# A change to a kernel

A Trainium2 kernel in raw Bass. Each change is traced through the code before it is run; then its result is given, and at the end why.

## The inputs

From the reference program:

~~~python
D_MODEL = 1024
BATCH = 1
SEQ = 256
DEPTH = 1
GLA_HEADS = 4
GLA_DK = D_MODEL // 16
GLA_DV = D_MODEL // 8
GLA_LOWRANK = 16
GLA_TAU = 16.0
GLA_CHUNK = 64
MOBA_HEADS = 4
MOBA_DH = 128
MOBA_BLOCK = 256
MOBA_TOPK = 3
MOBA_QCHUNK = 32
NUM_BUCKETS = 32
MAX_DISTANCE = 128
MAX_EXACT = NUM_BUCKETS // 2
D_FF = 2816
FFN_RES = 0.5
EPS = 1e-6
N_MOD = 9
GLA_QK_W = GLA_HEADS * GLA_DK
GLA_V_W = GLA_HEADS * GLA_DV
MOBA_W = MOBA_HEADS * MOBA_DH
IN_SIZES = (GLA_QK_W, GLA_QK_W, GLA_V_W, GLA_LOWRANK, GLA_V_W, MOBA_W, MOBA_W, MOBA_W, D_MODEL, D_MODEL)
IN_WIDTH = sum(IN_SIZES)
DEPTH_2 = 2
HEAD_DIM = 64
CONV_CH = 256
CONV_WIDTH = 3
HGRN_HEADS = 4
HGRN_DK = 64
HGRN_DV = 64
HGRN_QK = HGRN_HEADS * HGRN_DK
HGRN_WIDTH = HGRN_HEADS * HGRN_DV
CHUNK = 64
FOX_HEADS = 8
FOX_WIDTH = FOX_HEADS * HEAD_DIM
Q_BLOCK = 128
MIX_WIDTH = CONV_CH + HGRN_WIDTH + FOX_WIDTH
MIX_IN = sum(MIX_IN_SIZES)
MASK_VALUE = -1e30
_drawn_inputs = setup_inputs
def setup_inputs(seed=0):
    out = dict(first_inputs(seed))
    for name, value in second_inputs(seed + 1).items():
        if name != "x":
            out[name + "_2"] = value
    return out
def setup_inputs(seed=0):
    import zlib
    import numpy as np
    out = dict(_drawn_inputs(seed))
    spreads = {}
    factors = {'b_ada': 4.005,
     'norm_ff1': 4.383,
     'norm_mix': 2.799,
     'b_gla_lr': 5.848,
     'gla_norm': 6.442,
     'norm_ff2': 4.536,
     'ffn1_norm_2': 3.597,
     'hgrn_out_gain_2': 8.0,
     'fox_q_gain_2': 8.0,
     'fox_k_gain_2': 8.0,
     'ffn2_norm_2': 5.39}
    for name, (base, spread) in spreads.items():
        noise = np.random.default_rng([zlib.crc32(name.encode()), seed]).standard_normal(out[name].shape)
        drawn = base * np.exp(spread * noise) if base else spread * noise
        out[name] = __import__('jax').numpy.asarray(drawn.astype(out[name].dtype))
    for name, factor in factors.items():
        out[name] = (out[name] * factor).astype(out[name].dtype)
    return out
~~~

## The kernel

This version passes the check below. Parts that the changes do not touch are left out, as marked.

~~~python
from contextlib import ExitStack
import concourse.bass as bass
from concourse import mybir
import numpy as np
F32 = mybir.dt.float32
F32R = mybir.dt.float32r
U8 = mybir.dt.uint8
ALU = mybir.AluOpType
ACT = mybir.ActivationFunctionType
AX_X = mybir.AxisListType.X
P = 128
T = 256
TT = T // P
# ... lines 14 to 69 left out
def att_slot(m, s, side):
    if m == 0:
        return s - ATT_FIRST[m] if side else None
    return 2 * (s - ATT_FIRST[m]) + side - 1
# ... lines 74 to 79 left out
def count_units():
    n = 0
    names = sorted(FIRST, key=FIRST.get)
# ... lines 83 to 96 left out
def shape_constants():
# ... lines 98 to 113 left out
    key, query = i[:, None], i[None, :]
    for n, s in enumerate(LEVELS[1:]):
        if s:
            m[:, n] = (key // (2 * s) == query // (2 * s)) & (key % (2 * s) < s) & (query % (2 * s) >= s)
        else:
            m[:, n] = key == query
    return c, m.reshape(P, -1), by_distance
def build(nc, a, out):
    with ExitStack() as ctx:
        ctx.enter_context(nc.allow_non_contiguous_dma(reason="two vectors of a few elements"))
        def sb(name, shape, dt=F32):
            return ctx.enter_context(nc.sbuf_tensor(name, shape, dt))
        def sem(name):
            return ctx.enter_context(nc.semaphore(name))
# ... lines 128 to 166 left out
        rstd = sb("rstd", [P, T + TT])
# ... lines 168 to 210 left out
        lv = sb("lv", [P, TT, 512])
# ... lines 212 to 216 left out
        av = sb("av", [P, TT, 512])
# ... lines 218 to 235 left out
        psum = [ctx.enter_context(nc.psum_tensor(f"bank{i}", [P, 512], F32)) for i in range(2)]
        wide = ctx.enter_context(nc.psum_tensor("wide", [P, 1024], F32))
# ... lines 238 to 241 left out
        def bank_pair(t):
            return (accs, wide)[t % 2][:].rearrange("p (a c) -> p a c", a=2)
# ... lines 244 to 251 left out
        def keyed(hd):
            if hd % 2:
                return qz[:, hd], ak_odd[:, hd // 2]
            return qz[0:65, hd], ak_even[hd // 4][0:65, hd // 2 % 2]
# ... lines 256 to 309 left out
        xqk_ready, level_ready, level_taken = sem("xqk_ready"), sem("level_ready"), sem("level_taken")
# ... lines 311 to 386 left out
        def later_half(tile, s):
            return tile.rearrange("p (n b s) -> p n b s", b=2, s=s)[:, :, 1]
# ... lines 389 to 392 left out
        def out_bank(part, tt):
            if part == 0:
                return wide[:, tt * 512:(tt + 1) * 512]
            if part == 3:
                return acc[(UNIT["down5"] + 6) % 2][:, tt * T:(tt + 1) * T]
            return ((ps_score, ps_turn), (ps_stat, ps_mod))[part - 1][tt]
# ... lines 399 to 422 left out
        def _(sp):
# ... lines 424 to 460 left out
            def gate_rows(m):
                sp.wait_ge(negc_ready, m)
                sp.wait_ge(aq_free, m)
                for hd in range(8):
                    row = ak_odd[0:1, hd // 2] if hd % 2 else ak_even[hd // 4][64:65, hd // 2 % 2]
                    sp.dma_start(row, negc[hd:hd + 1]).then_inc(gates_in, 16)
# ... lines 467 to 497 left out
            staged = u[:].rearrange("p k t -> p (k t)").rearrange("p (a d) -> p a d", a=TT)
            for part, ks in enumerate(OUT_PARTS):
                c = slice(ks[0] * P, (ks[-1] + 1) * P)
# ... lines 501 to 504 left out
        def _(pool):
# ... lines 506 to 533 left out
            def level_scale(m, l):
# ... lines 535 to 540 left out
                if l >= 2:
                    pool.wait_ge(level_ready, m * len(LEVELS) + l - 1)
                nc.gpsimd.tensor_tensor(xl, halves(lk, s)[0], dl, ALU.mult)
                nc.gpsimd.tensor_tensor(xr, halves(lq, s)[1], dr, ALU.mult).then_inc(xqk_ready, 1)
            def conv(m):
# ... lines 546 to 548 left out
                def tap(w, hp):
                    at = B_CONV + 6 * (m - 1) + 2 * w + hp
                    return vec_b[:, at:at + 1]
                for hp in range(2):
                    link(nc.gpsimd.tensor_scalar(y[:, hp], x_[:, hp], tap(2, hp), 1.0, ALU.mult, ALU.mult))
                for w, back in ((1, 1), (0, 2)):
                    for hp in range(2):
                        link(nc.gpsimd.tensor_scalar(tmp[:, hp], x_[:, hp], tap(w, hp), 1.0, ALU.mult, ALU.mult))
# ... lines 557 to 597 left out
        def _(act):
# ... lines 599 to 610 left out
            def root_of_mean(name):
                i = STATS.index(name)
                act.wait_ge(stat, i + 1 + (i > 2))
                w = T if i < 3 else T + TT
# ... lines 615 to 646 left out
            def ffn(i):
# ... lines 648 to 684 left out
                if i == 5:
                    staged = u[:].rearrange("p k t -> p (k t)").rearrange("p (a d) -> p a d", a=TT)
                    for part, ks in enumerate(OUT_PARTS):
                        act.wait_ge(out_turned, part + 1)
                        for tt in range(TT):
                            ins = nc.scalar.copy(staged[:, tt, ks[0] * P:(ks[-1] + 1) * P],
                                                 out_bank(part, tt)[:, 0:len(ks) * P])
# ... lines 692 to 711 left out
            def lin_root(m, xs, w):
                act.wait_ge(lin_stat, m + 1)
                link(nc.scalar.activation(xs, wide[:, 0:w * T].rearrange("p (k t) -> p k t", t=T), ACT.Ln, bias=eps[:],
# ... lines 715 to 725 left out
            def mixer(m):
# ... lines 727 to 733 left out
                for s in range(steps):
# ... lines 735 to 738 left out
                    if s == (LIN_FIRST[m] - 1 if m else 1):
# ... lines 740 to 751 left out
                        if m:
                            for hp in range(2):
                                j = 2 * (m - 1) + hp
                                ins = nc.scalar.activation(gat[:, 14 + hp], gat[:, 12 + hp], ACT.Ln, bias=1.0,
# ... lines 756 to 780 left out
                    for side in range(2):
                        att_exp(m, att_slot(m, s, side))
                        if side == 0 and s == LIN_OUT[m] + (m == 0):
# ... lines 784 to 826 left out
            act.dma_start(u[:].rearrange("p k t -> p (k t)").rearrange("p (a d) -> p a d", a=TT),
# ... lines 828 to 832 left out
            for k in range(KD):
                act.wait_ge(x_turned, k + 1)
                at = wide[:, k % 2 * 512:k % 2 * 512 + T]
# ... lines 836 to 865 left out
        def _(dve):
# ... lines 867 to 872 left out
            def split_lo_half(n, side):
                if n >= len(COLS):
                    return
                c = slice(side * COLS[n] // 2, (side + 1) * COLS[n] // 2)
# ... lines 877 to 879 left out
                if side:
# ... lines 881 to 1138 left out
            def log_gates(m):
# ... lines 1140 to 1145 left out
                for hp in range(2):
                    for tt in range(TT):
                        v = la[:, hp, tt * P:(tt + 1) * P]
                        ins = nc.vector.tensor_tensor_scan(bcum[:, hp, tt * P:(tt + 1) * P], v, v, 0.0, ALU.add, ALU.bypass)
# ... lines 1150 to 1153 left out
            def keys(m):
                dve.wait_ge(kexp_out, m)
                for hp in range(2):
                    j = 2 * (m - 1) + hp
                    nc.vector.tensor_scalar(lk[:, hp], lk[:, hp], lb[:, 4 + j:5 + j], None, ALU.mult
# ... lines 1159 to 1165 left out
            def level_take(m, l):
                dve.wait_ge(level_ready, m * len(LEVELS) + l + 1)
                if m == 0 and l == 1:
                    dve.wait_ge(intra_clear, 1)
                if l == 0:
                    ins = nc.vector.tensor_copy(cross[:], wide[:].rearrange("p (a b c) -> p a b c", b=2, c=P)[:, :, 0])
                elif LEVELS[l]:
                    s_ = LEVELS[l]
                    where = later_half(level_mask[:, l - 1], s_).unsqueeze(1).to_broadcast([P, 4, P // (2 * s_), s_])
                    for j in range(2):
                        into = intra[:, 4 * j:4 * j + 4].rearrange("p a (n b s) -> p a n b s", b=2, s=s_)[:, :, :, 1]
                        ins = nc.vector.copy_predicated(into, where, wide[:, 512 * j:512 * j + 256].rearrange(
                            "p (a n s) -> p a n s", a=4, s=s_))
                else:
                    ins = nc.vector.copy_predicated(intra[:], level_mask[:, l - 1].unsqueeze(1).to_broadcast([P, 8, P]),
                                                    wide[:].rearrange("p (a c) -> p a c", c=P))
# ... lines 1182 to 1207 left out
            def qk_norm(m, j, part=0, odd=(0, 1)):
                dve.wait_ge(qk_root, 2 * (m - 1) + j + 1)
                at = (A_FQ if j == 0 else A_FK) + m - 1
                if j:
                    tiles = slice(2 * part, 2 * part + 2)
                    for b in odd:
                        r = slice(64 * b, 64 * b + 64)
# ... lines 1215 to 1220 left out
                for b in range(2):
                    r = slice(64 * b, 64 * b + 64)
# ... lines 1223 to 1226 left out
            def take(m, s):
# ... lines 1228 to 1262 left out
                else:
                    for tt in range(TT):
                        ins = v.tensor_scalar(dst[:, tt], ps[:, tt], rstd[:, T + tt:T + tt + 1], None, ALU.mult)
# ... lines 1266 to 1283 left out
            def split_mixed_lo(m, pairs):
                q = SPLITS.index("branch" if m == 0 else f"out{m}")
                for kk in pairs:
                    c = slice(2 * kk, 2 * kk + 2)
# ... lines 1288 to 1290 left out
            def mixer(m):
# ... lines 1292 to 1296 left out
                for s in range(STEPS[m]):
# ... lines 1298 to 1305 left out
                    if m == 0 and s == 0:
# ... lines 1307 to 1319 left out
                        for hp in range(2):
                            ins = nc.vector.tensor_scalar(gat[:, 8 + hp], ps_score[:, hp * T:(hp + 1) * T],
                                                          vec_a[:, A_BGL + hp:A_BGL + hp + 1], None, ALU.add)
# ... lines 1323 to 1333 left out
                    for side in range(2):
                        att_phase(m, att_slot(m, s, side))
                        if m == 0 and s == 2 and side == 0:
                            log_gates(m)
                        if side == 0:
                            split_lo_half(n0 + s + LO_LEAD, 0)
                        if m and s == 1 and side == 0:
# ... lines 1341 to 1343 left out
                        if m and side == 0 and s == LIN_FIRST[m]:
                            keys(m)
                        if side == 0 and s == LIN_OUT[m] + (m == 0):
                            dve.wait_ge(lin_ready, m + 1)
                            nc.vector.tensor_copy(lin, wide[:, 0:w * T].rearrange("p (k t) -> p k t", t=T)
# ... lines 1349 to 1465 left out
        def _(pe):
# ... lines 1467 to 1475 left out
            def feature_tiles(n, dst, tiles, width, kt):
                vh, vl = kview(whi, n % RING, KD, width), kview(wlo, n % RING, KD, width)
                for j in tiles:
                    c = slice(j * P, (j + 1) * P)
# ... lines 1480 to 1483 left out
            def first_tiles(n, dst, waits, parted=(KD - 2, None)):
                at, between = parted
                vh, vl = kview(whi, n % RING, KD, 256), kview(wlo, n % RING, KD, 256)
                for ks in (range(at), range(at, KD)):
                    if between and ks[0]:
                        between()
                    for j in range(2):
                        c = slice(j * P, (j + 1) * P)
# ... lines 1492 to 1501 left out
            def shift_tiles(n, banks, e=None, waits=None):
                vh, vl = kview(whi, n % RING, KD, 256), kview(wlo, n % RING, KD, 256)
                for ks in (range(KD), ) if waits is None else (range(KD - 2), range(KD - 2, KD)):
                    for j in range(2):
                        c = slice(j * P, (j + 1) * P)
# ... lines 1507 to 1513 left out
            def second_of_in0(n):
                banks = bank_pair(1)
                vh, vl = kview(whi, n % RING, KD, 256), kview(wlo, n % RING, KD, 256)
                for k in range(KD):
                    for j in range(2):
                        c = slice(j * P, (j + 1) * P)
# ... lines 1520 to 1528 left out
                    if k == 4:
                        pe.wait_ge(dve_glr, 1)
                        for hp in range(2):
                            ins = mm(ps_score[:, hp * T:(hp + 1) * T], wgl[:, hp * P:(hp + 1) * P], glr,
                                     start=True, stop=True)
                        ins.then_inc(pe_z, 1)
            def third_of_in0(n, dst):
                waits = KD * SPLITS.index("in0u")
                vh, vl = kview(whi, n % RING, KD, 256), kview(wlo, n % RING, KD, 256)
                for k in range(KD):
                    pe.wait_ge(ulo_ready, waits + k + 1)
                    for tt in range(TT):
                        c, d = slice(tt * P, (tt + 1) * P), dst[:, tt * 256:(tt + 1) * 256]
                        mm(d, uhi[:, k, c], vh[:, k], start=k == 0 and tt == 0, stop=False)
                        mm(d, uhi[:, k, c], vl[:, k], start=False, stop=False)
                        ins = mm(d, ulo[:, k, c], vh[:, k], start=False, stop=k == KD - 1 and tt == 1)
                return ins
            def token_tiles(n, dst, tiles):
                vh, vl = kview(whi, n % RING, KD, 256), kview(wlo, n % RING, KD, 256)
                for tt in tiles:
                    c = slice(tt * P, (tt + 1) * P)
                    for k in range(KD):
                        d = dst[:, tt * 256:(tt + 1) * 256]
# ... lines 1552 to 1591 left out
            def norm(name):
# ... lines 1593 to 1595 left out
                if i > 2:
                    for tt in range(TT):
                        ins = mm(ps_stat[:, T + tt:T + tt + 1], sumsq[:, tt * P:(tt + 1) * P], ones[:, 0:1],
                                 start=True, stop=True)
                ins.then_inc(stat, 1)
            def final_norms():
                pe.wait_ge(summed, 3)
                mm(ps_stat[:, 0:T], ones[:], sumsq[:], start=True, stop=True).then_inc(stat, 1)
                mm(ps_stat[:, T:2 * T], ones[:], sumsq_f[:, 0], start=True, stop=True).then_inc(stat_f, 1)
            def ffn(i, stats=None):
                n0, e0 = seg(f"up{i}")
                waits = KD * SPLITS.index(f"up{i}")
                def step(t, it=0):
                    if i == 0 and t % KD == 0 and (t or not isinstance(it, int)):
                        block_sum(t // KD - 1, it)
                    if i == 0 and t < 2 and isinstance(it, int):
                        pe.wait_ge(first_half, t + 1)
                    else:
                        chunk_in(n0 + t, it)
                    bank_free(e0 + t, it, RING)
                    if i == 1:
                        first = t == 0 and isinstance(it, int)
                        ins = shift_tiles(n0 + t, bank_pair(t), e0 if first else None, waits if first else None)
                    elif t == 0 and isinstance(it, int):
                        ins = first_tiles(n0, acc[e0 % 2], waits, (4, second_part) if i == 0 else (KD - 2, None))
                    elif i == 0 and t == 1 and isinstance(it, int):
                        ins = first_tiles(n0 + 1, acc[(e0 + 1) % 2], waits, (4, lambda: chunk_in(n0 + 1)))
                    else:
                        ins = feature_tiles(n0 + t, acc[(e0 + t) % 2], range(2), 2 * P, KD)
                    ins.then_inc(chunk_used, 1)
                if i == 0:
                    for t in range(2 * RING):
                        step(t)
                    with pe.Fori(2, (KF - HI_LEAD) // RING, 2) as it:
                        for t in range(2 * RING):
                            step(t, it)
                    for t in range((KF - HI_LEAD) // RING * RING, KF):
                        step(t)
                else:
                    up_turns(pe, i, step, stats)
                n0, e0 = seg(f"down{i}")
                if i == 0:
                    pe.wait_ge(later, 16 * len(later_loads))
                    mm(ps_turn[0:4, 0:384], rel[:], prob[0:NUM_BUCKETS, :], start=True, stop=True
                       ).then_inc(toe_psum, 1)
                def down(t, it=0):
                    if i == 0 and t == 1:
                        group_sum(2, it)
                    m, side = t // 2, t % 2
                    chunk_in(n0 + t, it)
                    if side == 0:
                        bank_free(e0 + m, it, 2)
                    if t < 2:
                        pe.wait_ge(hlo_ready, KF * i + KF // 2 * (side + 1))
                    vh = kview(whi, (n0 + t) % RING, KF // 2, P)
                    vl = kview(wlo, (n0 + t) % RING, KF // 2, P)
                    for k in range(KF // 2):
                        kk = side * (KF // 2) + k
                        ins = three(acc[(e0 + m) % 2][:, 0:T], vh[:, k], vl[:, k], hhi[:, kk], hlo[:, kk],
                                    kk == 0, kk == KF - 1)
                    ins.then_inc(chunk_used, 1)
                wide_ = 2 if i == 0 else 1
                turns = 2 * KD // RING - (i == 5)
                with pe.Fori(0, turns, wide_) as it:
                    for t in range(wide_ * RING):
                        down(t, it)
                for t in range(turns * RING, 2 * KD):
                    down(t)
                    if t in (12, 13, 14):
                        turn_out(t - 12)
            def turn_out(part):
                ks = OUT_PARTS[part]
                pe.wait_ge(evacuated, 2 + UNIT["down5"] + ks[-1] + 1)
                for k in ks:
                    for tt in range(TT):
                        ins = nc.tensor.transpose(out_bank(part, tt)[:, (k - ks[0]) * P:(k - ks[0] + 1) * P],
                                                  h[:, k, tt * P:(tt + 1) * P], ident)
                ins.then_inc(out_turned, 1)
            def level_column(hd, tt):
                return (4 * (hd % 2) + 2 * (hd // 2) + tt) * P
            def level_scores(m, l):
                s = LEVELS[l]
                c = m * len(LEVELS) + l
                if c:
                    pe.wait_ge(level_taken, c)
# ... lines 1681 to 1686 stand in the diff
                            r, hd = slice(64 * b, 64 * b + 64), 2 * hp + b
                            c = slice(tt * P, (tt + 1) * P)
                            j = level_column(hd, tt)
                            if l == 0:
                                ins = mm(wide[:, j:j + P], key[r, hp, c], query[r, hp, P:T], start=True, stop=True)
                            elif s:
                                j = 512 * b + (2 * hp + tt) * (P // 2)
                                ins = mm(wide[:, j:j + P // 2].rearrange("p (n s) -> p n s", s=s), key[r, hp, c],
                                         later_half(query[r, hp, c], s), start=True, stop=True)
                            else:
                                ins = mm(wide[:, j:j + P], key[r, hp, c], query[r, hp, c], start=True, stop=True)
                ins.then_inc(level_ready, 1)
            def lin_out(m):
                dv = LIN_DV[m]
                pe.wait_ge(level_taken, (m + 1) * len(LEVELS))
                for hd in range(4):
                    vals = [lv[:, tt, hd * dv:(hd + 1) * dv] for tt in range(TT)]
                    if m == 0:
                        dst = wide[:, hd * T:(hd + 1) * T]
                    else:
                        dst = wide[64 * (hd % 2):64 * (hd % 2) + 64, hd // 2 * T:(hd // 2 + 1) * T]
                    j = level_column(hd, 0) // P
                    mm(dst[:, 0:P], vals[0], intra[:, j], start=True, stop=True)
                    mm(dst[:, P:T], vals[0], cross[:, j // 2], start=True, stop=False)
                    ins = mm(dst[:, P:T], vals[1], intra[:, j + 1], start=False, stop=True)
                ins.then_inc(lin_ready, 1)
            def lin_norm(m):
                pe.wait_ge(lin_sq, m + 1)
                w = LIN_DV[m] * 4 // P
                xs = xqk[:].rearrange("p a b t -> p (a b t)")
                for j in range(w // 2):
                    ins = mm(wide[:, j * 512:(j + 1) * 512], ones[:] if m == 0 else same_head,
                             xs[:, j * 512:(j + 1) * 512], start=True, stop=True)
                ins.then_inc(lin_stat, 1)
            def att_scores(m, t):
                c = sum(ATT_HEADS[:m]) + t
                if c:
                    pe.wait_ge(exp_ready, 2 * c if t == 0 or m == 0 else 2 * c - 2)
                if m == 0:
                    q, k = aq[:, t], ak[:, t]
                else:
                    q, k = keyed(t)
                ps = score_bank(m, t)
                if m == 0 and t == 0:
                    pe.wait_ge(toe_in, 16)
                if m and t == 0:
                    pe.wait_ge(gates_in, 8 * 16 * m)
                if m and t % 4 < 2:
                    pe.wait_ge(qk_normed, 4 * (m - 1) + t // 4 * 2 + t % 4 + 1)
                for dst, qs, n in ((ps[:, 0:P], slice(0, P), P), (ps[:, P:3 * P], slice(P, T), T)):
                    mm(dst, q[:, qs], k[:, 0:n], start=True, stop=False)
                    if m == 0:
                        ins = mm(dst, anti, toe[:, t, T - n:T], start=False, stop=True)
                    else:
                        ins = mm(dst[:, n - P:n], ident_r[:], causal_r[:], start=False, stop=True)
                ins.then_inc(scores_ready, 1)
            def att_turn(m, t):
                c = sum(ATT_HEADS[:m]) + t
                pe.wait_ge(prob_ready, c + 1)
                if c:
                    pe.wait_ge(prob_t_ready, c)
                for j in range(3):
                    ins = nc.tensor.transpose(ps_turn[:, j * P:(j + 1) * P], prob[:, j * P:(j + 1) * P], ident)
                ins.then_inc(prob_turned, 1)
            def att_out(m, t):
                c = sum(ATT_HEADS[:m]) + t
                dh = ATT_DH[m]
                pe.wait_ge(prob_t_ready, c + 1)
                pair = (t, ) if m == 0 else (t - 1, t)
                if c >= len(pair):
                    pe.wait_ge(att_taken, c + 1 - len(pair))
                for tt, at, first, last in ((0, 0, True, True), (0, 1, True, False), (1, 2, False, True)):
                    for hd in pair:
                        r = slice(0, P) if m == 0 else slice(64 * (hd % 2), 64 * (hd % 2) + 64)
                        q = T if at == 0 else T + P
                        ins = mm(ps_stat[r, q:q + P], av[:, tt, hd * dh:(hd + 1) * dh],
                                 turned(m, hd)[:, at * P:(at + 1) * P], start=first, stop=last)
                ins.then_inc(att_ready, len(pair))
            def att_phase(m, t):
                if t is None:
                    return
                if 0 <= t < ATT_HEADS[m]:
                    att_scores(m, t)
                if 1 <= t < ATT_HEADS[m] + 1:
                    att_turn(m, t - 1)
                if 2 <= t < ATT_HEADS[m] + 2 and (m == 0 or t % 2):
                    att_out(m, t - 2)
            def qk_stat(m, j):
                c = 2 * (m - 1) + j
                for half_, ps in enumerate((ps_turn, ps_score)):
                    pe.wait_ge(qk_squared, 2 * c + half_ + 1)
                    mm(ps[:], same_head, qk_sq[:].rearrange("p k t -> p (k t)")[:, 512 * half_:512 * half_ + 512],
                       start=True, stop=True).then_inc(qk_summed, 1)
            def mixer(m):
                n0, e0 = seg(f"in{m}")
                waits = KD * SPLITS.index(f"in{m}")
                for s in range(STEPS[m]):
# ... lines 1784 to 1788 left out
                    if m == 0 and s == 0:
# ... lines 1790 to 1794 left out
                        for i in range(KD):
                            k, r = i % 4 * 2 + i // 4, slice(32 * (i % 4), 32 * (i % 4) + 32)
                            mm(ps_turn[r, 0:T], wlr_gain_room[:, k * GLR_N:k * GLR_N + 32], h[:, k], start=i < 4, stop=i >= 4)
                        for i in range(KD):
                            k, r = i % 4 * 2 + i // 4, slice(32 * (i % 4), 32 * (i % 4) + 32)
# ... lines 1800 to 1803 left out
                    elif s == 0:
# ... lines 1805 to 1807 left out
                        for i in range(KD):
                            k, r = i % 4 * 2 + i // 4, slice(32 * (i % 4), 32 * (i % 4) + 32)
# ... lines 1810 to 1816 left out
                    for side in range(2):
                        if s < (1 if m else 3):
                            continue
                        if IN_CHUNKS[m][s][2] == "t":
                            ins = token_tiles(n0 + s, dst, [side])
                        else:
                            ins = feature_tiles(n0 + s, dst, [side], 256, KD)
                        if side:
                            ins.then_inc(chunk_used, 1)
                        att_phase(m, att_slot(m, s, side))
                        if m and s == 1 and side == 0:
# ... lines 1828 to 1830 left out
                        if m and side == 0 and s == LIN_OUT[m]:
# ... lines 1832 to 1858 left out
                for ts, tiles in (((0, 1), order[:6]), ((0, 1), order[6:]), ((2,), order), ((3,), order)):
                    for t in ts:
# ... lines 1861 to 1864 left out
                        for j in range(2):
                            c = slice(j * P, (j + 1) * P)
# ... lines 1867 to 1883 left out
            for k in range(KD + 2):
                if k >= 2:
                    pe.wait_ge(x_taken, k - 1)
                if k < KD:
                    for tt in range(TT):
                        at = k % 2 * 512 + tt * P
                        ins = nc.tensor.transpose(wide[:, at:at + P],
                                                  xt[:, tt * D + k * P:tt * D + (k + 1) * P], ident)
# ... lines 1892 to 1932 left out
~~~

## The check

Each version is built for the chip and then run in the instruction-level simulator with its race detector on. The run must end, and the outputs must be finite and agree with the reference within bounds. A version can fail by a data race, a semaphore race, a deadlock, NaN or inf, wrong values, a read of memory that it has not written, or a refusal by the build. The simulator fills memory that was never written with NaN and refuses most reads of bytes that still belong to an earlier tile. The race detector takes semaphore waits and drains, with what follows from them, as order. Queue order serves between TensorE's matmuls and transposes, except in the row-tile case below; on another engine it does not order a compute instruction's write after an earlier compute instruction's read, whatever the distance. It also counts as data races, when nothing orders them, two engines on one PSUM bank and 32-partition quadrant, reads included; two matmuls from different row tiles of one tiling mode into one bank and quadrant; and two Pool instructions in which different Q7 cores both read or both write the same 16 partitions, the cores being counted from each operand's start partition. A wait on an engine's compute instruction covers its earlier compute instructions. Most reads of SBUF or PSUM bytes last written under another tensor's name are refused, padding included.

## Change 1, to the kernel above

~~~diff
--- before.py
+++ after.py
@@ -1681,6 +1681,16 @@
                 if s:
                     pe.wait_ge(xqk_ready, m * (len(LEVELS) - 1) + l + 1)
                 key, query = (xqk[:, l % 2], xqk[:, l % 2]) if s else (lk, lq)
+                if 0 < s <= 32:
+                    for i in range(8 * TT):
+                        hp, tt, b, side = i // (4 * TT), i // 4 % TT, i % 2, (i + i // 2) % 2
+                        r, hd, keys_ = slice(64 * b, 64 * b + 64), 2 * hp + b, slice(64 * side, 64 * side + 64)
+                        c = slice(tt * P + 64 * side, tt * P + 64 * side + 64)
+                        j = 512 * b + (2 * hp + tt) * (P // 2) + 32 * side
+                        ins = mm(wide[keys_, j:j + 32].rearrange("p (n s) -> p n s", s=s), key[r, hp, c],
+                                 later_half(query[r, hp, c], s), start=True, stop=True)
+                    ins.then_inc(level_ready, 1)
+                    return
                 for hp in range(2):
                     for tt in range(TT if l else 1):
                         for b in range(2):
~~~

### Trace

1. One hunk, in `level_scores`. For `0 < s <= 32` a loop of 16 matmuls replaces the eight of the old `elif s` arm and leaves by `return` after one `level_ready` increment. It touches `xqk[:, l % 2]` (read) and `wide` (two PSUM banks: columns 0–511 and 512–1023). Sizes become K=64, M=64, N=32. No buffer or semaphore is new.

2. Does the loop cover every tile once? `8 * TT` = 16.
   - i=0: hp 0, tt 0, b 0, side 0.
   - i=1: b 1, side (1+0)%2=1.
   - i=2: b 0, side (2+1)%2=1.
   - i=3: b 1, side (3+1)%2=0.
   - i=6: tt 1, b 0, side (6+3)%2=1.
   - i=8: hp 1, tt 0, b 0, side (8+4)%2=0.
   - i=15: hp 1, tt 1, b 1, side (15+7)%2=0.

   Each group of four gives all four (b, side) pairs, and i//4 walks (hp, tt). Coverage is complete.

3. Do output columns land where `level_take` reads? The old arm wrote 64 columns at `512 * b + (2 * hp + tt) * 64`. Now `j` adds `32 * side`. A 64-token slice through `later_half` gives 64/(2s) blocks of s: 1×32 for s=32, 32×1 for s=1, always 32 columns. In the old order, the first 32 later-half columns of a tile come from tokens 0–63 and the next from 64–127. For i=15, j = 512+192 = 704, inside 512–767. The layout agrees.

4. Keys of one side now meet only queries of the same side. Are the missing blocks needed? The mask is `key // (2 * s) == query // (2 * s)`, with 2s at most 64, so every true entry has key and query in the same 64-token half. The case s=64 has 2s=128 and crosses halves, but the guard leaves it on the old path. No selected score is lost.

5. `copy_predicated` still reads all of `wide[:, 512 * j:512 * j + 256]`, the unwritten off-diagonal blocks included. Are those bytes unwritten memory? The 128-token causal mask needs s=64 among `LEVELS[1:]`; the list itself is left out. In descending order, the s=64 level writes all 128 partitions over 0–255 and 512–767 through the old arm before any smaller s. The skipped blocks then hold earlier scores under the same name `wide`, and a false mask keeps them out of `intra`. The order of `LEVELS` is unprinted, though `m == 0 and l == 1` waiting on `intra_clear` fits a list that starts wide. Even in another order, the l=0 matmuls write only columns 0–127, 256–383 of each bank, so this point leans on the order.

6. `start=True` on all 16: can one clear another's result? The Trainium skill's PSUM page says `first_mm` clears bits over bank and written quadrants, not data. Every group is a single matmul with no later accumulation, so the data stay.

7. Do row tiles collide? Row tile is b (partitions 0–63 or 64–127) and bank is also b through `512 * b`. Neighbours i=0 and i=1 use tiles (0,0) in bank 0 and (64,64) in bank 1; i=1 and i=2 use different banks; i=0 and i=2 share bank 0 and row tile 0 but different quadrants. Never do two row tiles meet in one bank. Between levels, `pe.wait_ge(level_taken, c)` stands before the first matmul, and `lin_out` waits for `(m + 1) * len(LEVELS)`.

8. Are the operands legal? `key[r, hp, c]` and the query start at partition 64b together; the output starts at 64·side with 64 columns, so the tile position is (64b, 64·side). The Trainium skill's TensorE page lets row and column positions compose at 0/32/64/96, matched to operand starts. Whether `mm` adds a dtype restriction is not visible, since it and the `xqk` declaration are left out; outputs at partition 64 already occur in `lin_out`.

9. Semaphores: one `level_ready` per call, on i=15, and the `return` skips the old increment, so the count stays c+1. The TensorE page says matmuls complete in program order, so the last one covers the other fifteen, including different tiles. The `xqk_ready` wait stands above the branch; Pool's `level_ready` wait before reusing `xqk` keeps its meaning.

10. Weighing: no fault was followed to a failure. The riskiest access is the full-width masked read over the blocks no longer written; it is closed by the s=64 level's full write and by the mask line. Residual doubt lies in the unseen `LEVELS` order and `mm`. The forecast is a pass.

Verdict before the run: it passes the check (chance of passing: 84 in 100).

### Result

The version passed the check.

## Why change 1 passed

A near version read memory that it had not written, or went out of bounds:

~~~text
RuntimeError: Attempt to read data for psum tensor wide (id: 4) accessed memory that's partially uninitialized
~~~

From that version to this one:

~~~diff
--- before.py
+++ after.py
@@ -1682,16 +1682,12 @@
                     pe.wait_ge(xqk_ready, m * (len(LEVELS) - 1) + l + 1)
                 key, query = (xqk[:, l % 2], xqk[:, l % 2]) if s else (lk, lq)
-                if s <= 32:
+                if 0 < s <= 32:
                     for i in range(8 * TT):
                         hp, tt, b, side = i // (4 * TT), i // 4 % TT, i % 2, (i + i // 2) % 2
                         r, hd, keys_ = slice(64 * b, 64 * b + 64), 2 * hp + b, slice(64 * side, 64 * side + 64)
                         c = slice(tt * P + 64 * side, tt * P + 64 * side + 64)
-                        if s:
-                            j = 512 * b + (2 * hp + tt) * (P // 2) + 32 * side
-                            ins = mm(wide[keys_, j:j + 32].rearrange("p (n s) -> p n s", s=s), key[r, hp, c],
-                                     later_half(query[r, hp, c], s), start=True, stop=True)
-                        else:
-                            j = level_column(hd, tt) + 64 * side
-                            ins = mm(wide[keys_, j:j + 64], key[r, hp, c], query[r, hp, c], start=True, stop=True)
+                        j = 512 * b + (2 * hp + tt) * (P // 2) + 32 * side
+                        ins = mm(wide[keys_, j:j + 32].rearrange("p (n s) -> p n s", s=s), key[r, hp, c],
+                                 later_half(query[r, hp, c], s), start=True, stop=True)
                     ins.then_inc(level_ready, 1)
                     return
@@ -1708,4 +1704,6 @@
                                 ins = mm(wide[:, j:j + P // 2].rearrange("p (n s) -> p n s", s=s), key[r, hp, c],
                                          later_half(query[r, hp, c], s), start=True, stop=True)
+                            else:
+                                ins = mm(wide[:, j:j + P], key[r, hp, c], query[r, hp, c], start=True, stop=True)
                 ins.then_inc(level_ready, 1)
             def lin_out(m):
~~~

The place where it could most easily have broken is the masked read in `level_take`. `copy_predicated` takes every byte of its source, whatever the mask, while the new loop writes only two diagonal blocks, each of 64 keys by 32 later-half queries, of each 128-token tile.

For `s` from 1 to 32 the read is `wide[:, 512 * j:512 * j + 256]`, columns 0–255 and 512–767. Those columns hold earlier bytes under the name `wide` on all 128 partitions: the printed x transposes write them (`at = k % 2 * 512 + tt * P`), and so does a level with `s` = 64 on the old arm. The mask drops the leftovers.

The `s` = 0 level instead reads all of `wide`, 1024 columns. The near version's `if s <= 32:` sent it into the 64-column blocks at `level_column(hd, tt) + 64 * side`, with off-diagonal blocks unwritten. In columns 384–511 and 896–1023 no printed line certainly fills those blocks earlier. These are likely the bytes of "partially uninitialized"; the message names `wide`, not columns. `0 < s` and the restored `else` write eight full 128×128 tiles, all 1024 columns.

The deciding rule is the checker's, shown by the message: a read of PSUM never written is refused, and a false mask does not excuse it.

On a chip. No chip run of this version is shown, and a pass in the simulator leaves that open.

The trace in hindsight. Step 5 decided it: it tested the full-width read against the blocks no longer written. Recounted: 16 matmuls cover hp, tt, b and side once each; the last output is columns 704–735; row tile b stays in bank b.

Step 5 rested on the left-out `LEVELS` order. The printed x transposes reach the same columns 0–255 and 512–767, so the point need not lean on that order, provided they run before the mixers, as loading x suggests. Step 8 left `mm` open. The pass settles both for the checker. The trace did not contrast the `s` = 0 read of all 1024 columns, which the guard's `0 <` protects.

To carry over. When matmuls into PSUM are narrowed to the blocks a mask keeps, check for each level that the masked reader's whole source range was written earlier under that tensor's name, because the predicate does not narrow the read.
